# A change to a kernel

A Trainium2 kernel in raw Bass. Each change is traced through the code before it is run; then its result is given, and at the end why.

## The inputs

From the reference program:

~~~python
D_MODEL = 1024
BATCH = 1
SEQ = 256
DEPTH = 2
CHUNK = 64
N_MIXERS = 2
NORM_EPS = 1e-6
ATTN_HEADS = 16
ATTN_KV_HEADS = 4
ATTN_HEAD_DIM = 64
ATTN_GROUP = ATTN_HEADS // ATTN_KV_HEADS
ATTN_WINDOW = 128
WINDOW_CHUNKS = ATTN_WINDOW // CHUNK
ROPE_THETA = 10000.0
ATTN_IN_DIM = (ATTN_HEADS + 2 * ATTN_KV_HEADS) * ATTN_HEAD_DIM
HGRN_HEADS = 8
HGRN_KEY_DIM = D_MODEL // HGRN_HEADS
HGRN_VAL_DIM = D_MODEL // HGRN_HEADS
HGRN_IN_DIM = 4 * D_MODEL
PEER_HEADS = 8
PEER_N_KEYS = 128
PEER_N_EXPERTS = PEER_N_KEYS * PEER_N_KEYS
PEER_TOPK = 16
PEER_QUERY_DIM = 256
PEER_HALF = PEER_QUERY_DIM // 2
PEER_BLOCK = 128
N_ATTN_LAYERS = (DEPTH + N_MIXERS - 1) // N_MIXERS
N_HGRN_LAYERS = DEPTH // N_MIXERS
kernel_name = "hybrid_swa_hgrn2_peer_trunk"
_drawn_inputs = setup_inputs
def setup_inputs(seed: int = 0) -> dict:
    key = jax.random.key(seed)
    ks = jax.random.split(key, 16)
    f32 = jnp.float32
    nrm = lambda k, shape, scale: jax.random.normal(k, shape, f32) * scale
    return {
        'x': nrm(ks[0], (BATCH, SEQ, D_MODEL), 1.0),
        'mixer_norm': 1.0 + nrm(ks[1], (DEPTH, D_MODEL), 0.01),
        'attn_w_in': nrm(ks[2], (N_ATTN_LAYERS, D_MODEL, ATTN_IN_DIM), D_MODEL ** -0.5),
        'attn_sinks': nrm(ks[3], (N_ATTN_LAYERS, ATTN_HEADS), 0.5),
        'attn_w_out': nrm(ks[4], (N_ATTN_LAYERS, ATTN_HEADS * ATTN_HEAD_DIM, D_MODEL), (ATTN_HEADS * ATTN_HEAD_DIM) ** -0.5),
        'hgrn_w_in': nrm(ks[5], (N_HGRN_LAYERS, D_MODEL, HGRN_IN_DIM), D_MODEL ** -0.5),
        'hgrn_lb_raw': nrm(ks[6], (N_HGRN_LAYERS, HGRN_HEADS * HGRN_KEY_DIM), 0.5),
        'hgrn_out_norm': 1.0 + nrm(ks[7], (N_HGRN_LAYERS, HGRN_VAL_DIM), 0.01),
        'hgrn_w_out': nrm(ks[8], (N_HGRN_LAYERS, D_MODEL, D_MODEL), D_MODEL ** -0.5),
        'ffn_norm': 1.0 + nrm(ks[9], (DEPTH, D_MODEL), 0.01),
        'peer_w_q': nrm(ks[10], (DEPTH, D_MODEL, PEER_HEADS * PEER_QUERY_DIM), D_MODEL ** -0.5),
        'peer_sub_keys': nrm(ks[11], (DEPTH, PEER_HEADS, 2, PEER_N_KEYS, PEER_HALF), PEER_HALF ** -0.5),
        'peer_u': nrm(ks[12], (DEPTH, PEER_N_EXPERTS, D_MODEL), D_MODEL ** -0.5),
        'peer_v': nrm(ks[13], (DEPTH, PEER_N_EXPERTS, D_MODEL), D_MODEL ** -0.5),
        'final_norm': 1.0 + nrm(ks[14], (D_MODEL,), 0.01),
    }
def setup_inputs(seed=0):
    import zlib
    import numpy as np
    out = dict(_drawn_inputs(seed))
    spreads = {}
    factors = {'mixer_norm': 6.552,
     'attn_sinks': 8.0,
     'hgrn_out_norm': 42.442,
     'ffn_norm': 25.16,
     'peer_sub_keys': 2.669,
     'peer_u': 2.932,
     'final_norm': 33.047}
    for name, (base, spread) in spreads.items():
        noise = np.random.default_rng([zlib.crc32(name.encode()), seed]).standard_normal(out[name].shape)
        drawn = base * np.exp(spread * noise) if base else spread * noise
        out[name] = __import__('jax').numpy.asarray(drawn.astype(out[name].dtype))
    for name, factor in factors.items():
        out[name] = (out[name] * factor).astype(out[name].dtype)
    return out
~~~

## The kernel

This version passes the check below. Parts that the changes do not touch are left out, as marked.

~~~python
from contextlib import ExitStack
import numpy as np
import concourse.bass as bass
from concourse import mybir
F32 = mybir.dt.float32
U32 = mybir.dt.uint32
ALU = mybir.AluOpType
ACT = mybir.ActivationFunctionType
AX = mybir.AxisListType.X
P = 128
TILES = 2
D = 1024
KT = D // P
EPS = 1e-6
HALF = 512
ITERS = 4
GQ, HD = 4, 64
QK = (GQ + 1) * HD
AW = (GQ + 2) * HD
AIN = KT * AW
# ... lines 21 to 25 left out
PH, KEYS, TOPK = 8, 128, 16
# ... lines 27 to 29 left out
RING = 8
DIAGS = 4
PER = PH * TOPK
# ... lines 33 to 39 stand in the diff
ROUTE_PE = (103, 105, 0, 16, 40)
# ... lines 41 to 57 left out
    return ap.rearrange("p (n w) -> p n w", n=n)
# ... lines 59 to 65 stand in the diff
            return ctx.enter_context(nc.sbuf_tensor(name, shape, dtype))
        def ps(name, shape):
            return ctx.enter_context(nc.psum_tensor(name, shape, F32))
        def sem(name):
            return ctx.enter_context(nc.semaphore(name))
        ring = sb("ring", [P, RING * 2 * D])
        wmix = sb("wmix", [P, 2, 5 * D])
# ... lines 73 to 80 stand in the diff
        amask = sb("amask", [P, 128 + 192])
# ... lines 82 to 93 left out
        rstd = sb("rstd", [P, 1])
# ... lines 95 to 121 left out
        def part(words):
            at[0] += words
            assert at[0] <= MIX
            return mix[:, at[0] - words:at[0]]
        rot_c = part(QK)
        rot_s = part(QK)
# ... lines 128 to 134 stand in the diff
        pT = part(GQ * 2 * P)
# ... lines 136 to 157 left out
        acc = ps("acc", [P, D])
        y = ps("y", [P, D])
        rbank = ps("rbank", [P, HALF])
        ab = ps("ab", [P, 2, HALF])
# ... lines 162 to 172 stand in the diff
        slot_in = [sem(f"slot_in{k}") for k in range(RING)]
        out_done = sem("out_done")
# ... lines 175 to 184 stand in the diff
        a_o, a_on_ready, a_oT_ps, a_oT_ready = sem("a_o"), sem("a_on_ready"), sem("a_oT_ps"), sem("a_oT_ready")
        a_outproj = sem("a_outproj")
        h_proj, h_act, h_gs, h_odd = sem("h_proj"), sem("h_act"), sem("h_gs"), sem("h_odd")
        h_factors, h_score, h_scT = sem("h_factors"), sem("h_score"), sem("h_scT")
        h_o, h_sq, h_ims, h_rstd = sem("h_o"), sem("h_sq"), sem("h_ims"), sem("h_rstd")
        h_on_ready, h_oT_ps, h_oT_ready = sem("h_on_ready"), sem("h_oT_ps"), sem("h_oT_ready")
        h_outproj = sem("h_outproj")
        r_proj, r_qT, r_score, r_top = sem("r_proj"), sem("r_qT"), sem("r_score"), sem("r_top")
        r_done, r_gate, g_shift, g_exp = sem("r_done"), sem("r_gate"), sem("g_shift"), sem("g_exp")
        ROPE = ((cos_t[:], cos), (sin_t[:], sin))
        EARLY = ((amask[:], masks_attn), (sink_t[:], sinks.to_broadcast([P, 4 * GQ])))
        LATE = ((lbr[:], lb_raw), (iota16[:], iota_in.to_broadcast([P, TOPK])), (hmask[:], masks_hgrn),
                (ogain[:], out_gain.to_broadcast([P, P])))
# ... lines 198 to 206 stand in the diff
            return ring[:, k * 2 * D + D:(k + 1) * 2 * D]
        def own_tile(p):
            return p % 2
        def norm_at(p, tail):
            return 2 * p + 2 + tail
        def evacuations(p):
            return 2 * p + 1
        def banks0(g):
            return (ab[:, 0], ab[:, 1], cbank[:]) if g % 2 == 0 else (acc[:, 0:HALF], acc[:, HALF:D], rbank[:])
# ... lines 216 to 223 left out
        def unit_phase(p, unit):
            return p + 1 if unit < 2 else p
# ... lines 226 to 245 stand in the diff
            def load_hgrn_out(tile, i):
                n = tile * ITERS + i
# ... lines 248 to 261 stand in the diff
                    r = q - HEAD - HGRN_PERIOD * i
# ... lines 263 to 265 left out
                    to = (1, 0) if last else (tile, i + 1)
# ... lines 267 to 270 left out
                    elif r == 37:
                        load_hgrn_out(*to)
# ... lines 273 to 317 stand in the diff
                        hgrn_loads(p, q)
# ... lines 319 to 326 stand in the diff
        @block.gpsimd
        def _(pool):
# ... lines 329 to 339 stand in the diff
                    out=ring[:, k * 2 * D:(k + 1) * 2 * D], out_offset=None, in_=experts,
# ... lines 341 to 343 left out
        def _(act):
            link = InOrder(act, act_done)
            def copy(to, of, scale=1.0):
                return act.activation(to, of, ACT.Copy, scale=scale)
            def norm_squares(k, tile):
                act.activation(xn[:, tile], h[:, tile], ACT.Square, accum_out=ss[:]).then_inc(ss_ready, 1)
            def norm_sqrt(k):
                act.wait_ge(ims_ready, k + 1)
                act.activation(rstd[:], ims[:], ACT.Sqrt).then_inc(rstd_ready, 1)
# ... lines 353 to 355 left out
            def norm_xT(k, side):
                act.wait_ge(xT_ps, 2 * k + 1)
                copy(xTs[:, side, 0:4], ab[:, 0].rearrange("p (k t) -> p k t", k=4)).then_inc(xT_act, 1)
# ... lines 359 to 364 left out
            def v0(g):
                act.wait_ge(a_proj, g + 1)
                copy(vA[:, g], banks0(g)[0][:, QK:AW]).then_inc(a_v, 1)
            def qk0(g):
                act.wait_ge(a_qkT_ps, g + 1)
                copy(kA[:, g], banks0(g)[1][:, 2 * P:3 * P])
                copy(qkT[:, g % 2], banks0(g)[1][:, 0:3 * P]).then_inc(a_qkT, 1)
            def exp0(g):
                side = sm[:, g % 2 * HALF:(g % 2 + 1) * HALF]
                exps(g, P, lambda c: bands(side, GQ)[:, c], lambda c: bands(side, GQ)[:, c])
            def pT0(g):
                act.wait_ge(a_pT_ps, g + 1)
                copy(pT[:, g % 2 * HALF:(g % 2 + 1) * HALF], banks0(g)[1]).then_inc(a_pT_act, 1)
# ... lines 378 to 389 stand in the diff
                    w = 192
                    if i == 0:
                        act.wait_ge(cleared, 1)
                    exps(n, w, lambda g: bands(sm[:, 0:GQ * w], GQ)[:, g], lambda g: bands(prob, GQ)[:, g, 2 * P - w:2 * P])
                elif r == 17:
                    act.wait_ge(a_pT_ps, ITERS + 2 * i + 1)
                    copy(pT[:, 0:HALF], ab[:, 1]).then_inc(a_pT_act, 1)
                elif r == 22:
                    act.wait_ge(a_oT_ps, n + 1)
                    copy(a_oT[:, n % 2], cbank[:, 256:512]).then_inc(a_oT_ready, 1)
            def hgrn(tile, i, r):
# ... lines 401 to 421 left out
                elif r == 32:
                    act.wait_ge(h_oT_ps, n + 1)
                    copy(h_oT, cbank[:, 0:256]).then_inc(h_oT_ready, 1)
            def route_copy(p, unit):
# ... lines 426 to 428 left out
                copy(rqT[:, cols], bands(rbank_of(u)[:], RHC)[:, cols]).then_inc(r_qT, 1)
# ... lines 430 to 434 left out
            def foreground(n):
# ... lines 436 to 443 left out
                    act.wait_ge(slots_free, n - DIAGS + 1)
# ... lines 445 to 460 stand in the diff
                for unit in range(2, UNITS):
# ... lines 462 to 465 left out
                if p == 3:
# ... lines 467 to 473 stand in the diff
                    act.wait_ge(h_ready, evacuations(p) + 1)
# ... lines 475 to 479 left out
                for unit in range(2):
                    if q == ROUTE_PE[unit] + 2:
                        route_copy(p, unit)
# ... lines 483 to 495 stand in the diff
            exp0(0)
# ... lines 497 to 510 left out
            pT0(3)
# ... lines 512 to 524 stand in the diff
                    foreground(p * PER + q)
                    beside(p, q)
            act.wait_ge(h_ready, evacuations(PHASES) - 1)
# ... lines 528 to 530 left out
        def _(dve):
            link = InOrder(dve, dve_done)
            def norm_ims(k):
# ... lines 534 to 550 stand in the diff
                dve.tensor_tensor(bands(rot_c, GQ + 1), qk, c.broadcast_to([P, GQ + 1, HD]), ALU.mult)
                dve.tensor_tensor(bands(rot_s, GQ + 1)[:, :, 0:32], qk[:, :, 32:64], sn[:, :, 0:32].broadcast_to(heads), ALU.mult)
                link(dve.tensor_tensor(bands(rot_s, GQ + 1)[:, :, 32:64], qk[:, :, 0:32], sn[:, :, 32:64].broadcast_to(heads), ALU.mult))
            def rotated(n):
                to = rqk[:, n % 2]
                dve.tensor_tensor(to[:, 0:QK], rot_c, rot_s, ALU.add)
                dve.tensor_tensor(to[:, QK:QK + HD], rot_c[:, QK - HD:QK], rot_s[:, QK - HD:QK], ALU.add).then_inc(a_rope, 1)
            def shifts(n, i, source):
# ... lines 559 to 563 left out
                dve.tensor_scalar(nm[:, g2], mxs[:, g2], -1.0, None, ALU.mult).then_inc(a_nm, 1)
# ... lines 565 to 569 left out
            def weigh(n, bank):
                dve.wait_ge(a_o, n + 1)
                dve.tensor_tensor(bands(a_on[:, n % 2], GQ), bands(bank[:, 0:GQ * HD], GQ),
                                  rden[:, n % 2].unsqueeze(2).broadcast_to([P, GQ, HD]), ALU.mult).then_inc(a_on_ready, 1)
# ... lines 574 to 576 left out
            def mask0(g):
                dve.wait_ge(a_score, g + 1)
                side = bands(sm[:, g % 2 * HALF:(g % 2 + 1) * HALF], GQ)
# ... lines 580 to 584 left out
            def attention(i, r):
# ... lines 586 to 592 stand in the diff
                    dve.wait_ge(a_score, n + 1)
                    for half, bank in ((0, ab[:, 1]), (1, cbank[:])):
                        last = dve.scalar_tensor_tensor(
                            bands(sm[:, 0:GQ * w], GQ)[:, half:GQ:2], bands(bank[:, 0:2 * w], 2),
                            HD ** -0.5, amask[:, 128:320].unsqueeze(1).broadcast_to([P, 2, w]), ALU.mult, ALU.add)
                    link(last)
                elif r == 14:
                    shifts(n, i, bands(sm[:, 0:GQ * w], GQ))
                elif r == 16:
                    denominators(n)
                elif r == 18:
                    dve.wait_ge(a_pT_ps, ITERS + 2 * i + 2)
                    dve.tensor_copy(pT[:, HALF:D], cbank[:]).then_inc(a_pT_dve, 1)
                elif r == 20:
                    weigh(n, cbank[:])
            def produce(level):
                to = kq[:, level % 2]
                if level == 1:
                    dve.tensor_tensor(to[:, 2 * P:4 * P], hq, pre, ALU.mult).then_inc(h_factors, 1)
                else:
                    dve.tensor_tensor(to, hkq, sufpre, ALU.mult).then_inc(h_factors, 1)
# ... lines 614 to 621 left out
            def consume(tile, i, level):
                dve.wait_ge(h_score, levels_before(tile, i) + level + 1)
                side = (cbank[:], ab[:, 1])[level % 2][:, 0:256]
# ... lines 625 to 664 left out
            def top(u, c):
                if c == scored(u).start:
                    dve.wait_ge(r_score, u + 1)
                source = rbank_of(u)[:, c * KEYS:(c + 1) * KEYS]
# ... lines 669 to 709 left out
            def compare(u):
# ... lines 711 to 714 left out
                to, shape = grid_of(u)
                link(dve.tensor_tensor(to, cabf[:, hs].rearrange("p h c k -> p (h c k)").unsqueeze(2).broadcast_to(shape),
                                       iota16[:].unsqueeze(1).broadcast_to(shape), ALU.is_equal))
            def pick(u):
                cs = scored(u)
                to = picks[:, cs].rearrange("p c (k a) -> p c k a", a=TOPK)
                link(dve.tensor_tensor(to, to, sif[:, cs].unsqueeze(2).broadcast_to([P, cs.stop - cs.start, TOPK, TOPK]), ALU.mult))
            def choose(u):
                hs = heads_of(u)
                p, count = u // UNITS, hs.stop - hs.start
                to, _ = grid_of(u)
# ... lines 726 to 730 left out
            def gates(u):
# ... lines 732 to 737 left out
                dve.tensor_tensor(gate[:, own_tile(p), here].rearrange("p (h k) -> p h k", k=TOPK), ge[:, hs],
                                  ginv[:, hs].unsqueeze(2).broadcast_to([P, count, TOPK]), ALU.mult).then_inc(r_gate, count)
# ... lines 740 to 756 left out
            def route_head(u, t):
# ... lines 758 to 768 left out
                    choose(u)
# ... lines 770 to 776 stand in the diff
            def beside(p, q):
                tile = 1 - own_tile(p)
# ... lines 779 to 790 stand in the diff
                    dve.wait_ge(lb_exp, 1)
# ... lines 792 to 794 left out
                    dve.tensor_scalar(one_lb[:], lb[:], -1.0, 1.0, ALU.mult, ALU.add).then_inc(lb_ready, 1)
# ... lines 796 to 798 left out
                if p == 3:
# ... lines 800 to 806 stand in the diff
                    if p == 0:
                        dve.wait_ge(a_outproj, 2 * ITERS)
                    else:
                        dve.wait_ge(h_outproj, p * ITERS)
                    add_up(tile, y[:])
                    if p == 0:
                        link(dve.memset(scT, 0.0))
# ... lines 814 to 830 stand in the diff
            denominators(0)
# ... lines 832 to 841 left out
            denominators(3)
# ... lines 843 to 851 stand in the diff
            for t in range(6):
# ... lines 853 to 859 left out
                    beside(p, q)
# ... lines 861 to 879 stand in the diff
                pe.wait_ge(a_rope, n + 1)
# ... lines 881 to 883 left out
            def project_out(n, c, j, w):
                last = nc.tensor.matmul(y[:, j * HALF:(j + 1) * HALF], a_oT[:, n % 2, c * P:(c + 1) * P],
                                        w[:, c * D + j * HALF:c * D + (j + 1) * HALF], start=n % ITERS == 0 and c == 0, stop=True,
                                        skip_group_check=True)
# ... lines 888 to 899 stand in the diff
                transpose_qk(g, banks0(g)[1])
# ... lines 901 to 909 left out
            def pt0(g):
                pe.wait_ge(a_exp, g + 1)
                side = sm[:, g % 2 * HALF:(g % 2 + 1) * HALF]
# ... lines 913 to 926 left out
            def out0(g):
                pe.wait_ge(a_oT_ready, g + 1)
                pe.wait_ge(wout0_in[g], 16)
                for c in range(2):
                    for j in range(2):
                        project_out(g, c, j, wout0(g))
# ... lines 933 to 948 stand in the diff
                    for g in range(GQ):
# ... lines 950 to 952 left out
                        at_ = g // 2 * w
# ... lines 954 to 956 left out
                elif r in (16, 17):
                    pe.wait_ge(a_exp, n + 1)
                    bank = (ab[:, 1], cbank)[r - 16]
                    for g in range(2 * (r - 16), 2 * (r - 16) + 2):
                        for b in range(2):
                            to = (g % 2 * 2 + b) * P
                            last = nc.tensor.transpose(bank[:, to:to + P], prob[:, (g * 2 + b) * P:(g * 2 + b + 1) * P], ident[:])
                    last.then_inc(a_pT_ps, 1)
                elif r == 19:
                    pe.wait_ge(a_pT_act, n + 1)
                    pe.wait_ge(a_pT_dve, i + 1)
# ... lines 968 to 982 stand in the diff
                    pe.wait_ge(whgrn_in[j], 16 * (n + 1))
# ... lines 984 to 991 left out
                else:
                    ks = (range(0, 3), range(3, 6), range(6, 8))[s - 4]
# ... lines 994 to 997 left out
            def scores(tile, i, level):
                pe.wait_ge(h_factors, levels_before(tile, i) + level + 1)
                if level == 1:
                    pe.wait_ge(h_gs, tile * ITERS + i + 1)
# ... lines 1002 to 1007 left out
            def hgrn(tile, i, r):
# ... lines 1009 to 1015 left out
                elif r == 26:
# ... lines 1017 to 1020 left out
                    for j in range(HH):
                        own = slice(j * P, (j + 1) * P)
                        to = cbank[:, 256 + j * P:256 + (j + 1) * P]
# ... lines 1024 to 1046 left out
                if c == scored(u).stop - 1 and ks[-1] == KT - 1:
                    last.then_inc(r_proj, 1)
# ... lines 1049 to 1058 stand in the diff
                pe.wait_ge(r_qT, u + 1)
                cs = scored(u)
                for c in range(cs.start, cs.stop):
                    last = nc.tensor.matmul(rbank_of(u)[:, c * KEYS:(c + 1) * KEYS], rqT[:, c],
# ... lines 1063 to 1069 stand in the diff
                for j in range(2):
                    last = nc.tensor.matmul(acc[:, j * HALF:(j + 1) * HALF], diag[:, n % DIAGS], v_rows(k)[:, j * HALF:(j + 1) * HALF],
                                            start=n % PER == 0, stop=True, skip_group_check=True)
# ... lines 1073 to 1084 stand in the diff
                        route_begin(u)
# ... lines 1086 to 1089 left out
                if p == 3:
# ... lines 1091 to 1101 stand in the diff
                        route_begin(u)
                    if 0 <= s < 2:
                        route_project(u, 2 * unit + s, range(KT))
# ... lines 1105 to 1119 stand in the diff
            s0(0)
# ... lines 1121 to 1142 left out
            out0(2)
# ... lines 1144 to 1158 stand in the diff
                        foreground(p * PER + q - 1)
                    beside(p, q)
            foreground(PHASES * PER - 1)
def shape_constants():
# ... lines 1163 to 1166 left out
    cos = np.concatenate([c, c], 1).reshape(TILES, P, HD).transpose(1, 0, 2)
    sin = np.concatenate([-s, s], 1).reshape(TILES, P, HD).transpose(1, 0, 2)
# ... lines 1169 to 1182 left out
def lay_out(a):
# ... lines 1184 to 1187 left out
    attn_in = np.stack([rows_by_partition(np.concatenate(
        [q[:, g * 256:(g + 1) * 256], k[:, g * 64:(g + 1) * 64], v[:, g * 64:(g + 1) * 64]], 1)).reshape(P, -1) for g in range(4)])
    attn_out = a["attn_w_out"][0].reshape(4, 2, P, D).transpose(0, 2, 1, 3).reshape(4, P, 2 * D)
# ... lines 1191 to 1193 left out
    wq = a["peer_w_q"].reshape(2, KT, P, ITERS, RHC, P).transpose(0, 3, 2, 1, 4, 5).reshape(2 * ITERS, P, -1)
# ... lines 1195 to 1207 stand in the diff
    from concourse.bass_utils import run_bass_kernel_spmd
# ... lines 1209 to 1216 left out
~~~

## The check

Each version is built for the chip and then run in the instruction-level simulator with its race detector on. The run must end, and the outputs must be finite and agree with the reference within bounds. A version can fail by a data race, a semaphore race, a deadlock, NaN or inf, wrong values, a read of memory that it has not written, or a refusal by the build. The simulator fills memory that was never written with NaN and refuses most reads of bytes that still belong to an earlier tile.

## Change 1, to the kernel above

~~~diff
--- before.py
+++ after.py
@@ -33,7 +33,8 @@
 PHASES = 4
 LOWEST = -3.4e38
 HEAD = 8
-ATTN_PERIOD = 20
+ATTN_HEAD = -6
+ATTN_PERIOD = 16
 HGRN_PERIOD = 17
 MIXED = 96
 UNITS = 5
@@ -59,7 +60,7 @@
 def levels_before(tile, i):
     per = LEVELS + 1
     return i * per if tile == 0 else ITERS * per + i * (per + 1)
-def trunk(nc, x, cos, sin, masks_attn, masks_hgrn, ident_in, iota_in, gains, sinks, lb_raw, out_gain,
+def trunk(nc, x, cos, sin, masks_attn, masks_hgrn, ident_in, iota_in, gains, mixer_gain, sinks, lb_raw, out_gain,
           attn_in, attn_out, hgrn_in, hgrn_out, route_w, experts, out):
     with ExitStack() as ctx:
         def sb(name, shape, dtype=F32):
@@ -73,8 +74,9 @@
         wroute = sb("wroute", [P, (KT + 1) * RHC * P])
         h = sb("h", [P, TILES, D])
         xn = sb("xn", [P, TILES, D])
-        xTs = sb("xTs", [P, 2, KT, P])
-        gain = sb("gain", [P, 2, D])
+        xTs = sb("xTs", [P, 3, KT, P])
+        gain = sb("gain", [P, D])
+        gainT = sb("gainT", [P, 2, KT])
         ident = sb("ident", [P, P])
         cos_t = sb("cos_t", [P, TILES, HD])
         sin_t = sb("sin_t", [P, TILES, HD])
@@ -128,7 +130,6 @@
         rqk = bands(part(2 * (QK + HD)), 2)
         qkT = bands(part(2 * 3 * P), 2)
         vA = bands(part(ITERS * HD), ITERS)
-        v_cur = part(HD)
         kA = bands(part(ITERS * P), ITERS)
         sm = part(2 * HALF)
         prob = part(GQ * 2 * P)
@@ -162,11 +163,10 @@
         cbank = ps("cbank", [P, HALF])
         x0_in, x1_in, ident_sem = sem("x0_in"), sem("x1_in"), sem("ident_sem")
         rope_in, early_in, late_in = sem("rope_in"), sem("early_in"), sem("late_in")
-        gain_in = [sem("gain_in0"), sem("gain_in1")]
+        gain_in, gainT_in = sem("gain_in"), sem("gainT_in")
         wattn0_in = [sem(f"wattn0_in{g}") for g in range(ITERS)]
+        wattn0_rest = sem("wattn0_rest")
         wout0_in = [sem(f"wout0_in{g}") for g in range(ITERS)]
-        wattn_in = [sem("wattn_in0"), sem("wattn_in1")]
-        wout_in = [sem("wout_in0"), sem("wout_in1")]
         whgrn_in = [sem("whgrn_in0"), sem("whgrn_in1")]
         whgrn_out_in = sem("whgrn_out_in")
         wroute_in = sem("wroute_in")
@@ -175,10 +175,11 @@
         dve_done, act_done = sem("dve_done"), sem("act_done")
         h_ready, ss_ready, ims_ready, rstd_ready = sem("h_ready"), sem("ss_ready"), sem("ims_ready"), sem("rstd_ready")
         norm_done = sem("norm_done")
-        xT_ps, xT_act, xT_dve = sem("xT_ps"), sem("xT_act"), sem("xT_dve")
+        xT_ps, xT_act, xT_dve, xT_mix = sem("xT_ps"), sem("xT_act"), sem("xT_dve"), sem("xT_mix")
         lb_zero, lb_exp, lb_ready = sem("lb_zero"), sem("lb_exp"), sem("lb_ready")
         cleared, warm_ready = sem("cleared"), sem("warm_ready")
         dots_ready, diag_ready, slots_free = sem("dots_ready"), sem("diag_ready"), sem("slots_free")
+        a_stash = sem("a_stash")
         a_proj, a_v, a_rope, a_qkT_ps, a_qkT = sem("a_proj"), sem("a_v"), sem("a_rope"), sem("a_qkT_ps"), sem("a_qkT")
         a_score, a_nm, a_exp = sem("a_score"), sem("a_nm"), sem("a_exp")
         a_pT_ps, a_pT_act, a_pT_dve = sem("a_pT_ps"), sem("a_pT_act"), sem("a_pT_dve")
@@ -198,9 +199,17 @@
         def win0(g):
             return ring[:, g * AIN:(g + 1) * AIN]
         def wout0(g):
-            if g < 2:
-                return ring[:, 4 * AIN + g * 2 * D:4 * AIN + (g + 1) * 2 * D]
-            return wmix[:, 1, (g - 2) * 2 * D:(g - 1) * 2 * D]
+            return wmix[:, g // 2, g % 2 * 2 * D:(g % 2 + 1) * 2 * D]
+        def stash(g):
+            return wmix[:, g // 2, 4 * D + g % 2 * AW:4 * D + (g % 2 + 1) * AW]
+        def slot_of(n):
+            return (n + 6) % RING
+        def pair_at(p, at_):
+            return at_ if p % 2 == 0 else (3, 0, 1, 2)[at_]
+        def route_loads(p, at_):
+            return 7 * (p // 2) + (at_ + 1 if p % 2 == 0 else 4 + at_)
+        def ring_groups(k):
+            return (1, 2, 2, 3, 4, 4)[k]
         def u_rows(k):
             return ring[:, k * 2 * D:k * 2 * D + D]
         def v_rows(k):
@@ -226,20 +235,10 @@
         block = ctx.enter_context(nc.Block())
         @block.sync
         def _(sp):
-            def load_attn_in(i):
-                if i == 1:
-                    sp.wait_ge(a_outproj, ITERS)
-                elif i >= 2:
-                    sp.wait_ge(a_proj, ITERS + i - 1)
-                sp.dma_start(wmix[:, i % 2, 0:AIN], attn_in[i]).then_inc(wattn_in[i % 2], 16)
-            def load_attn_out(i):
-                if i >= 2:
-                    sp.wait_ge(a_outproj, ITERS + i - 1)
-                sp.dma_start(wmix[:, i % 2, AIN:5 * D], attn_out[i]).then_inc(wout_in[i % 2], 16)
             def load_hgrn_in(tile, i, j):
                 n = (tile * ITERS + i) * 2 + j
                 if n < 2:
-                    sp.wait_ge(a_outproj, 2 * ITERS - 1 + j)
+                    sp.wait_ge(a_outproj, ITERS + 2 + 2 * j)
                 else:
                     sp.wait_ge(h_proj, n - 1)
                 sp.dma_start(wmix[:, j, 0:HIN], hgrn_in[i * 2 + j]).then_inc(whgrn_in[j], 16)
@@ -248,14 +247,14 @@
                 if n > 0:
                     sp.wait_ge(h_outproj, n)
                 sp.dma_start(wmix[:, :, HIN:5 * D], hgrn_out[i]).then_inc(whgrn_out_in, 16)
-            def load_route(p, pair):
-                if p or pair:
-                    sp.wait_ge(r_score, p * UNITS + (0, 2, 3, 4)[pair])
-                sp.dma_start(wroute[:], route_w[(p // 2) * ITERS + pair]).then_inc(wroute_in, 16)
-            def load_gain(slot, row, after):
+            def load_route(p, at_):
+                if p or at_:
+                    sp.wait_ge(r_score, p * UNITS + (0, 2, 3, 4)[at_])
+                sp.dma_start(wroute[:], route_w[(p // 2) * ITERS + pair_at(p, at_)]).then_inc(wroute_in, 16)
+            def load_gain(row, after):
                 if after:
                     sp.wait_ge(norm_done, after)
-                sp.dma_start(gain[:, slot], gains[row:row + 1].to_broadcast([P, D])).then_inc(gain_in[slot], 16)
+                sp.dma_start(gain[:], gains[row:row + 1].to_broadcast([P, D])).then_inc(gain_in, 16)
             def hgrn_loads(p, q):
                 tile = 1 - own_tile(p)
                 for i in range(ITERS):
@@ -273,45 +272,38 @@
             sp.dma_start(h[:, 0], x[0]).then_inc(x0_in, 16)
             for to, of in ROPE:
                 sp.dma_start(to, of).then_inc(rope_in, 16)
-            load_gain(0, 0, 0)
-            sp.dma_start(win0(0), attn_in[0]).then_inc(wattn0_in[0], 16)
+            half = AIN // 2
+            sp.dma_start(win0(0)[:, 0:half], attn_in[0][:, 0:half]).then_inc(wattn0_in[0], 16)
+            sp.dma_start(win0(0)[:, half:AIN], attn_in[0][:, half:AIN]).then_inc(wattn0_rest, 16)
+            sp.dma_start(h[:, 1], x[1]).then_inc(x1_in, 16)
+            sp.wait_ge(x0_in, 16)
             sp.dma_start(win0(1), attn_in[1]).then_inc(wattn0_in[1], 16)
+            sp.wait_ge(wattn0_rest, 16)
             sp.dma_start(win0(2), attn_in[2]).then_inc(wattn0_in[2], 16)
-            sp.dma_start(wout0(0), attn_out[0]).then_inc(wout0_in[0], 16)
+            sp.wait_ge(wattn0_in[1], 16)
             sp.dma_start(win0(3), attn_in[3]).then_inc(wattn0_in[3], 16)
-            for g in range(1, ITERS):
+            sp.wait_ge(wattn0_in[2], 16)
+            for g in range(ITERS):
                 sp.dma_start(wout0(g), attn_out[g]).then_inc(wout0_in[g], 16)
-            load_gain(1, 2, 0)
             load_route(0, 0)
-            sp.dma_start(h[:, 1], x[1]).then_inc(x1_in, 16)
+            load_gain(2, 0)
             for to, of in LATE:
                 sp.dma_start(to, of).then_inc(late_in, 16)
-            load_attn_in(0)
-            load_attn_out(0)
-            load_attn_in(1)
-            load_attn_out(1)
             load_route(0, 1)
             for p in range(PHASES):
                 for q in range(PER):
-                    if q == 5 and p in (0, 2):
-                        load_gain(0, (1, 0, 4)[p], norm_at(p, 0) + 1)
                     if q == 10:
                         load_route(p, 2)
                     elif q == 26:
                         load_route(p, 3)
-                    elif q == 50 and p < 3:
+                    elif q == 50 and p == 1:
                         load_route(p + 1, 0)
                     elif q == 109 and p < 3:
                         load_route(p + 1, 1)
                     if p == 0:
-                        for i in (2, 3):
-                            if q == HEAD + ATTN_PERIOD * (i - 2) + 8:
-                                load_attn_in(i)
-                            elif q == HEAD + ATTN_PERIOD * (i - 2) + 27:
-                                load_attn_out(i)
-                        if q == 75:
+                        if q == 37:
                             load_hgrn_in(0, 0, 0)
-                        elif q == 96:
+                        elif q == 69:
                             load_hgrn_in(0, 0, 1)
                             load_hgrn_out(0, 0)
                     elif p < 3:
@@ -319,8 +311,8 @@
                     if p == 3 and q == 5:
                         sp.wait_ge(norm_done, norm_at(3, 0) + 1)
                         sp.dma_start(out[0], xn[:, 0]).then_inc(out_done, 16)
-                    if q == 100 and p == 0:
-                        load_gain(1, 3, norm_at(0, 1) + 1)
+                    if q == 100 and p in (0, 2):
+                        load_gain((3, 0, 4)[p], norm_at(p, 1) + 1)
             sp.wait_ge(norm_done, norm_at(3, 1) + 1)
             sp.dma_start(out[1], xn[:, 1]).then_inc(out_done, 16)
             sp.wait_ge(out_done, 16 * TILES)
@@ -329,11 +321,11 @@
             pool.memset(warm[:], 1.0).then_inc(warm_ready, 1)
             pool.memset(prob, 0.0).then_inc(cleared, 1)
             for n in range(PHASES * PER):
-                tile, q, k = own_tile(n // PER), n % PER, n % RING
+                tile, q, k = own_tile(n // PER), n % PER, slot_of(n)
                 if n % TOPK == 0:
                     pool.wait_ge(r_done, n // TOPK + 1)
-                if n == 0:
-                    pool.wait_ge(a_outproj, ITERS)
+                if n < RING and k < 6:
+                    pool.wait_ge(a_proj, ITERS + ring_groups(k))
                 if n >= RING:
                     pool.wait_ge(slots_free, n - RING + 1)
                 pool.indirect_dma_start(
@@ -378,12 +370,12 @@
             def oT0(g):
                 act.wait_ge(a_oT_ps, g + 1)
                 copy(a_oT[:, g % 2], banks0(g)[2][:, 256:512]).then_inc(a_oT_ready, 1)
+            def stash_qkv(g):
+                act.wait_ge(a_proj, ITERS + g + 1)
+                copy(stash(g), acc[:, g % 2 * HALF:g % 2 * HALF + AW]).then_inc(a_stash, 1)
             def attention(i, r):
                 n = ITERS + i
-                if r == 8:
-                    act.wait_ge(a_proj, n + 1)
-                    copy(v_cur, ab[:, 0, QK:AW]).then_inc(a_v, 1)
-                elif r == 11:
+                if r == 11:
                     act.wait_ge(a_qkT_ps, n + 1)
                     copy(qkT[:, n % 2], ab[:, 1, 0:3 * P]).then_inc(a_qkT, 1)
                 elif r == 15:
@@ -445,16 +437,11 @@
                 copy(diag[:, n % DIAGS], ident[:], scale=coef[:, k:k + 1]).then_inc(diag_ready, 1)
             def beside(p, q):
                 tile = 1 - own_tile(p)
-                if q == 2:
-                    if p:
-                        act.wait_ge(h_ready, evacuations(p))
-                    else:
-                        act.wait_ge(x1_in, 16)
+                if q == 2 and p:
+                    act.wait_ge(h_ready, evacuations(p))
                     norm_squares(norm_at(p, 0), tile)
-                elif q == 3:
+                elif q == 3 and p:
                     norm_sqrt(norm_at(p, 0))
-                elif q == 6 and p < 3:
-                    norm_xT(norm_at(p, 0), 0)
                 elif q == 91 and p == 0:
                     act.wait_ge(lb_zero, 1)
                     act.activation(lbe[:], lbp[:], ACT.Exp).then_inc(lb_exp, 1)
@@ -467,7 +454,7 @@
                     return
                 for i in range(ITERS):
                     if p == 0:
-                        attention(i, q - HEAD - ATTN_PERIOD * i)
+                        attention(i, q - ATTN_HEAD - ATTN_PERIOD * i)
                     else:
                         hgrn(tile, i, q - HEAD - HGRN_PERIOD * i)
                 if q == MIXED + 1:
@@ -483,13 +470,16 @@
                     elif q == ROUTE_EXP[unit]:
                         route_exp(p, unit)
             act.dma_start(ident[:], ident_in).then_inc(ident_sem, 16)
+            act.dma_start(gainT[:], mixer_gain).then_inc(gainT_in, 16)
             for to, of in EARLY:
                 act.dma_start(to, of).then_inc(early_in, 16)
             warm_table(0)
             act.wait_ge(x0_in, 16)
             norm_squares(0, 0)
             norm_sqrt(0)
-            norm_xT(0, 0)
+            act.wait_ge(x1_in, 16)
+            norm_squares(1, 1)
+            norm_sqrt(1)
             v0(0)
             qk0(0)
             v0(1)
@@ -512,13 +502,16 @@
             warm_table(1)
             oT0(3)
             act.wait_ge(h_ready, 1)
-            norm_squares(1, 0)
-            norm_sqrt(1)
-            norm_xT(1, 1)
+            norm_squares(2, 0)
+            norm_sqrt(2)
+            norm_xT(2, 1)
             for unit in range(2):
                 route_copy(-1, unit)
+            stash_qkv(0)
             for unit in range(2):
                 route_exp(-1, unit)
+            for g in range(1, ITERS):
+                stash_qkv(g)
             for p in range(PHASES):
                 link.restart()
                 for q in range(PER):
@@ -534,17 +527,28 @@
                 dve.wait_ge(ss_ready, k + 1)
                 link(dve.tensor_scalar(ms[:], ss[:], 1.0 / D, EPS, ALU.mult, ALU.add))
                 dve.reciprocal(ims[:], ms[:]).then_inc(ims_ready, 1)
-            def norm_scale(k, tile, slot, loads):
-                dve.wait_ge(gain_in[slot], 16 * loads)
+            def norm_scale(k, tile, loads):
+                dve.wait_ge(gain_in, 16 * loads)
                 dve.wait_ge(rstd_ready, k + 1)
-                dve.scalar_tensor_tensor(xn[:, tile], h[:, tile], rstd[:], gain[:, slot], ALU.mult, ALU.mult).then_inc(norm_done, 1)
+                dve.scalar_tensor_tensor(xn[:, tile], h[:, tile], rstd[:], gain[:], ALU.mult, ALU.mult).then_inc(norm_done, 1)
+            def norm_plain(k, tile):
+                dve.wait_ge(rstd_ready, k + 1)
+                dve.tensor_scalar(xn[:, tile], h[:, tile], rstd[:], None, ALU.mult).then_inc(norm_done, 1)
+            def gained(k, side, layer, half, source):
+                dve.wait_ge(xT_ps, 2 * k + half + 1)
+                ks = slice(4 * half, 4 * half + 4)
+                dve.tensor_tensor(xTs[:, side, ks], source.rearrange("p (k t) -> p k t", k=4),
+                                  gainT[:, layer, ks].unsqueeze(2).broadcast_to([P, 4, P]), ALU.mult).then_inc(xT_mix, 1)
             def norm_xT(k, side):
                 dve.wait_ge(xT_ps, 2 * k + 2)
                 dve.tensor_copy(xTs[:, side, 4:8], ab[:, 1].rearrange("p (k t) -> p k t", k=4)).then_inc(xT_dve, 1)
             def add_up(tile, bank):
                 dve.tensor_tensor(h[:, tile], h[:, tile], bank, ALU.add).then_inc(h_ready, 1)
             def rotate(n, tile, bank):
-                dve.wait_ge(a_v, n + 1)
+                if tile == 0:
+                    dve.wait_ge(a_v, n + 1)
+                else:
+                    dve.wait_ge(a_stash, n - ITERS + 1)
                 qk = bands(bank[:, 0:QK], GQ + 1)
                 heads = [P, GQ + 1, HD // 2]
                 c, sn = cos_t[:, tile].unsqueeze(1), sin_t[:, tile].unsqueeze(1)
@@ -586,7 +590,7 @@
                 n = ITERS + i
                 w = 192
                 if r == 8:
-                    rotate(n, 1, ab[:, 0])
+                    rotate(n, 1, stash(i))
                 elif r == 9:
                     rotated(n)
                 elif r == 13:
@@ -770,7 +774,7 @@
                 else:
                     gates(u)
             def foreground(n):
-                tile, k = own_tile(n // PER), n % RING
+                tile, k = own_tile(n // PER), slot_of(n)
                 dve.wait_ge(slot_in[k], 16 * (n // RING + 1))
                 dve.tensor_tensor_reduce(out=u_rows(k), in0=u_rows(k), in1=xn[:, tile], scale=1.0, scalar=0.0,
                                          op0=ALU.mult, op1=ALU.add, accum_out=dots[:, n % TOPK:n % TOPK + 1]).then_inc(dots_ready, 1)
@@ -779,12 +783,14 @@
                 if q == 1 and p:
                     dve.wait_ge(slots_free, p * PER)
                     add_up(tile, acc[:])
-                elif q == 3:
+                elif q == 3 and p:
                     norm_ims(norm_at(p, 0))
-                elif q == 4:
-                    norm_scale(norm_at(p, 0), tile, 0, (1, 2, 2, 3)[p])
-                elif q == 7 and p < 3:
-                    norm_xT(norm_at(p, 0), 0)
+                elif q == 4 and p == 3:
+                    norm_scale(norm_at(p, 0), tile, 3)
+                elif q == 4 and p:
+                    norm_plain(norm_at(p, 0), tile)
+                elif q in (6, 7) and p in (1, 2):
+                    gained(norm_at(p, 0), 0, 1, q - 6, ab[:, q - 6])
                 if p == 0 and q == 90:
                     dve.tensor_tensor(lbp[:], lbr[:], lbr[:], ALU.subtract).then_inc(lb_zero, 1)
                 elif p == 0 and q == 92:
@@ -800,7 +806,7 @@
                     return
                 for i in range(ITERS):
                     if p == 0:
-                        attention(i, q - HEAD - ATTN_PERIOD * i)
+                        attention(i, q - ATTN_HEAD - ATTN_PERIOD * i)
                     else:
                         hgrn(tile, i, q - HEAD - HGRN_PERIOD * i)
                 if q == MIXED:
@@ -814,17 +820,23 @@
                 elif q == MIXED + 2:
                     norm_ims(norm_at(p, 1))
                 elif q == MIXED + 3:
-                    norm_scale(norm_at(p, 1), tile, 1, (1, 2, 2)[p])
+                    norm_scale(norm_at(p, 1), tile, (1, 2, 2)[p])
                 elif q == MIXED + 6:
                     norm_xT(norm_at(p, 1), 1)
                 for unit in range(2):
                     if q in HEAD_DVE[unit]:
                         route_head((p + 1) * UNITS + unit, HEAD_DVE[unit].index(q))
             norm_ims(0)
-            norm_scale(0, 0, 0, 1)
-            norm_xT(0, 0)
+            norm_plain(0, 0)
+            dve.wait_ge(gainT_in, 16)
+            gained(0, 0, 0, 0, ab[:, 0])
+            gained(0, 0, 0, 1, ab[:, 1])
+            norm_ims(1)
+            norm_plain(1, 1)
             dve.wait_ge(rope_in, 16 * len(ROPE))
             rope0(0)
+            gained(1, 2, 0, 0, y[:, 0:HALF])
+            gained(1, 2, 0, 1, y[:, HALF:D])
             dve.wait_ge(early_in, 16 * len(EARLY))
             mask0(0)
             rope0(1)
@@ -843,9 +855,9 @@
             weigh(3, banks0(3)[2])
             dve.wait_ge(a_outproj, ITERS)
             add_up(0, y[:])
-            norm_ims(1)
-            norm_scale(1, 0, 1, 1)
-            norm_xT(1, 1)
+            norm_ims(2)
+            norm_scale(2, 0, 1)
+            norm_xT(2, 1)
             dve.wait_ge(late_in, 16 * len(LATE))
             for t in range(6):
                 route_head(0, t)
@@ -861,19 +873,19 @@
             dve.wait_ge(slots_free, PHASES * PER)
             add_up(1, acc[:])
             norm_ims(norm_at(3, 1))
-            norm_scale(norm_at(3, 1), 1, 0, 3)
+            norm_scale(norm_at(3, 1), 1, 3)
         @block.tensor
         def _(pe):
-            def transposes(k, tile, half):
+            def transposes(k, tile, half, to):
                 if half == 0:
                     pe.wait_ge(norm_done, k + 1)
                 for c in range(4):
                     at_ = (half * 4 + c) * P
-                    last = nc.tensor.transpose(ab[:, half, c * P:(c + 1) * P], xn[:, tile, at_:at_ + P], ident[:])
+                    last = nc.tensor.transpose(to[:, c * P:(c + 1) * P], xn[:, tile, at_:at_ + P], ident[:])
                 last.then_inc(xT_ps, 1)
-            def project_qkv(to, w, ks):
+            def project_qkv(to, side, w, ks):
                 for k in ks:
-                    last = nc.tensor.matmul(to[:, 0:AW], xTs[:, 0, k], w[:, k * AW:(k + 1) * AW], start=k == 0, stop=k == KT - 1)
+                    last = nc.tensor.matmul(to[:, 0:AW], xTs[:, side, k], w[:, k * AW:(k + 1) * AW], start=k == 0, stop=k == KT - 1)
                 if ks[-1] == KT - 1:
                     last.then_inc(a_proj, 1)
             def transpose_qk(n, bank):
@@ -888,12 +900,23 @@
                 if c == 1 and j == 1:
                     last.then_inc(a_outproj, 1)
             def p0(g, part_):
-                if part_ == 0:
+                if g == 0:
+                    pe.wait_ge(xT_mix, part_ + 1)
+                    pe.wait_ge((wattn0_in[0], wattn0_rest)[part_], 16)
+                elif part_ == 0:
                     pe.wait_ge(wattn0_in[g], 16)
                     if g >= 2:
                         pe.wait_ge(a_v, g - 1)
                         pe.wait_ge(a_rope, g - 1)
-                project_qkv(banks0(g)[0], win0(g), range(part_ * 4, part_ * 4 + 4))
+                project_qkv(banks0(g)[0], 0, win0(g), range(part_ * 4, part_ * 4 + 4))
+            def ahead(g, ks):
+                if ks[0] == 0:
+                    if g == 0:
+                        pe.wait_ge(xT_mix, 4)
+                        pe.wait_ge(a_rope, ITERS)
+                    elif g >= 2:
+                        pe.wait_ge(a_stash, g - 1)
+                project_qkv(acc[:, g % 2 * HALF:(g % 2 + 1) * HALF], 2, win0(g), ks)
             def t0(g):
                 if g >= 2:
                     pe.wait_ge(a_pT_act, g - 1)
@@ -933,16 +956,7 @@
             def attention(i, r):
                 n = ITERS + i
                 w = 192
-                if 0 <= r < KT:
-                    if r == 0:
-                        pe.wait_ge(wattn_in[i % 2], 16 * (i // 2 + 1))
-                        if i > 0:
-                            pe.wait_ge(a_v, n)
-                            pe.wait_ge(a_rope, n)
-                    project_qkv(ab[:, 0], wmix[:, i % 2, 0:AIN], range(r, r + 1))
-                elif r == 10:
-                    if i == 0:
-                        pe.wait_ge(xT_dve, norm_at(0, 0) + 1)
+                if r == 10:
                     transpose_qk(n, ab[:, 1])
                 elif r == 12:
                     pe.wait_ge(a_qkT, n + 1)
@@ -968,15 +982,14 @@
                     for g in range(GQ):
                         to = cbank[:, g * HD:(g + 1) * HD]
                         nc.tensor.matmul(to, pT[:, g * 2 * P:(g * 2 + 1) * P], vA[:, i], start=True, stop=False)
-                        last = nc.tensor.matmul(to, pT[:, (g * 2 + 1) * P:(g * 2 + 2) * P], v_cur, start=False, stop=True)
+                        last = nc.tensor.matmul(to, pT[:, (g * 2 + 1) * P:(g * 2 + 2) * P], stash(i)[:, QK:AW], start=False, stop=True)
                     last.then_inc(a_o, 1)
                 elif r == 21:
                     ot(n, cbank)
                 elif 23 <= r < 27:
                     if r == 23:
                         pe.wait_ge(a_oT_ready, n + 1)
-                        pe.wait_ge(wout_in[i % 2], 16 * (i // 2 + 1))
-                    project_out(n, (r - 23) // 2, (r - 23) % 2, wmix[:, i % 2, AIN:5 * D])
+                    project_out(n, (r - 23) // 2, (r - 23) % 2, wout0(i))
             def project(n, j, s):
                 w = wmix[:, j, 0:HIN].rearrange("p (k c) -> p k c", k=KT)
                 if s == 0:
@@ -1049,10 +1062,10 @@
             def route_begin(u):
                 p, unit = u // UNITS, u % UNITS
                 if unit != 1:
-                    pe.wait_ge(wroute_in, 16 * (4 * p + max(unit - 1, 0) + 1))
+                    pe.wait_ge(wroute_in, 16 * route_loads(p, max(unit - 1, 0)))
                 if unit == 0:
-                    pe.wait_ge(xT_act, norm_at(p - 1, 1) + 1)
-                    pe.wait_ge(xT_dve, norm_at(p - 1, 1) + 1)
+                    pe.wait_ge(xT_act, p + 1)
+                    pe.wait_ge(xT_dve, p + 1)
                 if u > 0 and unit != 1:
                     pe.wait_ge(r_top, u)
             def route_scores(u):
@@ -1063,7 +1076,7 @@
                                             wroute[:, (KT * RHC + c) * P:(KT * RHC + c + 1) * P], start=True, stop=True)
                 last.then_inc(r_score, 1)
             def foreground(n):
-                p, k = n // PER, n % RING
+                p, k = n // PER, slot_of(n)
                 pe.wait_ge(diag_ready, n + 1)
                 if n % PER == 0 and p:
                     pe.wait_ge(h_ready, evacuations(p))
@@ -1073,12 +1086,11 @@
                 last.then_inc(slots_free, 1)
             def beside(p, q):
                 tile = 1 - own_tile(p)
-                if p < 3:
+                if p in (1, 2):
                     if q in (5, 6):
-                        transposes(norm_at(p, 0), tile, q - 5)
+                        transposes(norm_at(p, 0), tile, q - 5, ab[:, q - 5])
                     elif q == HEAD:
-                        pe.wait_ge(xT_act, norm_at(p, 0) + 1)
-                        pe.wait_ge(xT_dve, norm_at(p, 0) + 1)
+                        pe.wait_ge(xT_mix, 2 * p + 4)
                 for unit in range(2, UNITS):
                     u, s = p * UNITS + unit, q - ROUTE_PE[unit]
                     if s == 0:
@@ -1091,11 +1103,11 @@
                     return
                 for i in range(ITERS):
                     if p == 0:
-                        attention(i, q - HEAD - ATTN_PERIOD * i)
+                        attention(i, q - ATTN_HEAD - ATTN_PERIOD * i)
                     else:
                         hgrn(tile, i, q - HEAD - HGRN_PERIOD * i)
                 if q in (MIXED + 4, MIXED + 5):
-                    transposes(norm_at(p, 1), tile, q - MIXED - 4)
+                    transposes(norm_at(p, 1), tile, q - MIXED - 4, ab[:, q - MIXED - 4])
                 for unit in range(2):
                     u, s = (p + 1) * UNITS + unit, q - ROUTE_PE[unit]
                     if s == 0:
@@ -1105,15 +1117,15 @@
                     elif q == ROUTE_SCORE[unit]:
                         route_scores(u)
             pe.wait_ge(cleared, 1)
-            for _ in range(4):
+            for _ in range(7):
                 nc.tensor.matmul(rbank[:], prob[:, 0:P], prob[:, 0:HALF], start=True, stop=True)
             pe.wait_ge(ident_sem, 16)
-            transposes(0, 0, 0)
-            transposes(0, 0, 1)
-            pe.wait_ge(xT_act, 1)
-            pe.wait_ge(xT_dve, 1)
+            transposes(0, 0, 0, ab[:, 0])
+            transposes(0, 0, 1, ab[:, 1])
             p0(0, 0)
             p0(0, 1)
+            transposes(1, 1, 0, y[:, 0:HALF])
+            transposes(1, 1, 1, y[:, HALF:D])
             p0(1, 0)
             t0(0)
             p0(1, 1)
@@ -1144,15 +1156,19 @@
             o0(3)
             ot(3, banks0(3)[2])
             out0(3)
-            transposes(1, 0, 0)
-            transposes(1, 0, 1)
+            ahead(0, range(0, 6))
+            transposes(2, 0, 0, ab[:, 0])
+            transposes(2, 0, 1, ab[:, 1])
             route_begin(0)
             for c in range(2):
                 route_project(0, c, range(KT))
             route_scores(0)
             for c in range(2, 4):
                 route_project(1, c, range(KT))
+            ahead(0, range(6, KT))
             route_scores(1)
+            for g in range(1, ITERS):
+                ahead(g, range(KT))
             for p in range(PHASES):
                 for q in range(PER):
                     if p or q:
@@ -1195,13 +1211,14 @@
     keys = a["peer_sub_keys"].reshape(2, ITERS, RHC, KEYS, P).transpose(0, 1, 4, 2, 3).reshape(2 * ITERS, P, -1)
     return {
         "x": a["x"].reshape(TILES, P, D),
+        "mixer_gain": a["mixer_norm"].reshape(2, KT, P).transpose(2, 0, 1),
         "gains": np.concatenate([a["mixer_norm"], a["ffn_norm"], a["final_norm"][None]]),
         "sinks": a["attn_sinks"], "lb_raw": a["hgrn_lb_raw"][0].reshape(8, P).T, "out_gain": a["hgrn_out_norm"],
         "attn_in": attn_in, "attn_out": attn_out, "hgrn_in": hgrn_in, "hgrn_out": hgrn_out,
         "route_w": np.concatenate([wq, keys], 2),
         "experts": np.concatenate([a["peer_u"], a["peer_v"]], 2).reshape(2 * EXPERTS, 2 * D),
     }
-_ORDER = ["x", "cos", "sin", "masks_attn", "masks_hgrn", "ident_in", "iota_in", "gains", "sinks", "lb_raw", "out_gain",
+_ORDER = ["x", "cos", "sin", "masks_attn", "masks_hgrn", "ident_in", "iota_in", "gains", "mixer_gain", "sinks", "lb_raw", "out_gain",
           "attn_in", "attn_out", "hgrn_in", "hgrn_out", "route_w", "experts"]
 def kernel(**inputs):
     import concourse.bacc as bacc
~~~

### Trace

1. Hunks in order.
- Constants: `ATTN_HEAD = -6`, `ATTN_PERIOD = 16`.
- `trunk` gains `mixer_gain`.
- SBUF: `xTs` gets a third side, `gain` shrinks to one row, `gainT` [P,2,KT] is new, and `v_cur` is gone.
- Semaphores: `gain_in` single; `gainT_in`, `wattn0_rest`, `xT_mix`, `a_stash` new; `wattn_in`, `wout_in` removed.
- Helpers: `wout0` moves to `wmix[0:4D]`, `stash` to `wmix[4D:]`; `slot_of`, `pair_at`, `route_loads`, `ring_groups` are new.
- SP: new load order, seven route loads per two phases, gain loads at q=100.
- Pool: per-slot `a_proj` waits.
- ACT: `stash_qkv`, early norm 1, ffn norm becomes k=2.
- DVE: `norm_plain`, `gained`, `rotate` from the stash.
- PE: `ahead` projects tile 1 into `acc`; transposes of tile 1 go to `y`; seven warm matmuls.
- Host: `mixer_gain` in the dict and in `_ORDER`.

2. Space. `xTs` grows 4096 bytes per partition, `gain` shrinks 4096, `gainT` adds 64. The total cannot be formed, because the mix size is left out. Growth is 64 bytes. The semaphore count drops by one net (four removed, three added, the gain pair exchanged).

3. Norm counts. Norms now run k=0 (tile 0), 1 (tile 1), 2 (tile 0, ffn), then `norm_at(0,1)`=3, 4, 5, ... up to 9. Phase 0 no longer performs norm 2 in its head (`q == 3 and p`), and the prologue does it. Transposes give `xT_ps` 2, 4, 6, 8, then 10 at k=4, so `2 * k + half + 1` = 9, 10 fits. `norm_done` stays k+1.

4. Does the early norm 1 trample `ss`, `ims` or `rstd`? ACT writes `ss` again only after `norm_sqrt(0)` waited `ims_ready` 1, set after `ms` was read. DVE rewrites `ims` after `norm_plain(0,0)` waited `rstd_ready` 1. ACT rewrites `rstd` after `ims_ready` 2, which follows `norm_plain(0,0)` in the DVE's strict FIFO. `h[:,1]` is covered by `x1_in`. The three cells hold.

5. Does the gain reach the right channel? `gained` multiplies the transposed chunk k, partition p, by `gainT[p, layer, k]`. The host gives `reshape(2, KT, P).transpose(2, 0, 1)`, so the entry is channel 128k+p, as in the transpose. Layer 0 is used for attention and layer 1 for p=1,2. One PSUM input, one SBUF input and an fp32 SBUF output are legal. `gainT_in` is awaited before the first use. `_ORDER` and the `trunk` signature place `mixer_gain` alike.

6. `xT_mix`: prologue 1, 2, 3, 4; p=1 gives 5, 6; p=2 gives 7, 8. PE waits `2 * p + 4` = 6 and 8 before the HGRN loop at `HEAD`. `xT_act` and `xT_dve` are now incremented only by ffn norms: 1 in the prologue, p+2 in phase p's tail. `route_begin` for phase p waits p+1, so 1, 2, 3, 4. These agree.

7. Gain rows. Load 1 is row 2, used by k=2 and 3. Load 2 is row 3 after `norm_done` 4, used by k=5, 7. Load 3 is row 4 after `norm_done` 8, used by 8 and 9. With `(1,2,2)[p]` and 3 in the calls, no load overwrites a row still wanted.

8. Route weights. Loads: (0,0),(0,1),(0,2),(0,3) = 1..4; (1,1),(1,2),(1,3) = 5..7; (2,0)..(2,3) = 8..11; (3,1)..(3,3) = 12..14. `route_loads(1,0)`=4, (1,3)=7, (2,0)=8, (3,0)=11, (3,3)=14. Phase 1 units 0 and 1 reuse pair 3, still in `wroute`, since (1,1) waits `r_score` 7. Does using pair order 3,0,1,2 give wrong heads? Weights and keys travel together in `route_w`, and the PEER output sums over all heads, so only summation order changes.

9. Ring. AIN = 8·384 = 3072 words, so four windows fill 12288 words, exactly slots 0-5. Slots 6 and 7 take n=0 and 1 without an `a_proj` wait; `wout0` no longer lives there. Slot 1 (2048..4096) spans g 0,1 → 2; slot 3 (6144..8192) is g 2 → 3; slot 4 (8192..10240) spans g 2,3 → 4. Each entry of `(1, 2, 2, 3, 4, 4)` is right. n=8 returns to slot 6 with `slot_in` 32 and `slots_free` 1; n=511 gives slot 5, count 64·16. Pool, DVE and PE all use `slot_of`.

10. `ahead`. Target `acc` low for g=0, 2 and high for 1, 3. At g=0, earlier readers of `acc` low are v0(3) and the rotation of g=3; `a_rope` 4 covers DVE, and `rotate` waited on `a_v`. `acc` high was last read by `pT0(3)`, awaited before `o0(3)`. g=2 waits `a_stash` 1, g=3 waits 2. The group of g=0 stays open across transposes into `ab` and route work in `rbank_of`, whose definition is left out; its slices of a 512-wide bank beside named `rbank` give no sign of `acc`. Later, `foreground(0)` writes `acc` after `diag_ready` 1, which ACT raises after `stash_qkv(3)`.

11. Could the prologue deadlock? ACT does `route_copy` 0, 1, then `stash_qkv(0)`, which needs `a_proj` 5. PE issues `ahead(0, range(6, KT))` after route projections, before `route_scores(1)`. `ahead(3)` needs `stash_qkv(1)`, behind `route_exp`; those depend on scores 0 and 1, already issued on PE. In the head, PE waits `norm_done` 2 after both p0(0) parts, while DVE has done gained(0) by then. No cycle shows.

12. `y` as a transpose target: gained(1) reads it on DVE. The first write after is out0(0), which needs `a_oT_ready` 1, from ACT, from PE, from DVE `weigh(0)`, later in DVE order than gained. That chain is closed.

13. Attention in phase 0. i=0 has r=6 at q=0, so r=8 falls on q=2, PE r=10 on q=4. i=3 has r=26 at q=68, before the q=96 `add_up`. At overlap, r=24..26 of i meets 8..10 of i+1: `project_out` reads `a_oT[n % 2]` and writes `y`, while the next uses `rot`, `rqk` and `ab[:,1]`, last read at r=18 at the latest. `transpose_qk(4)` into `ab[:,1]` waits `a_rope` 5, and DVE's `norm_xT(2,1)` read precedes it. `a_v` stops at 4 and no printed wait asks for more.

14. Stash against reload. HGRN loads write `wmix[:,0]` after `a_outproj` 6 (i=0,1 finished with `wout0(0)`, `wout0(1)`) and `wmix[:,1]` after 8. `load_hgrn_out` covers the stash columns and follows the wait for 8 on SP. PE's read of `stash(i)[:, QK:AW]` follows `a_stash` through DVE's `rotate` and `a_rope`. SP's waits at q=37 and 69 depend on nothing issued later by SP.

15. Is cbank free at the earlier q=6/7 scores? They follow `a_rope` 5, so all DVE prologue work is finished. Hidden `rbank_of` and the prologue head loops leave a small doubt.

16. Weighing: no fault was met. The riskiest new access is the reuse of `acc` by `ahead`, closed by `pe.wait_ge(a_rope, ITERS)`, `pe.wait_ge(a_stash, g - 1)` and the `diag_ready` order. The forecast is a pass.

Verdict before the run: it passes the check (chance of passing: 85 in 100).

### Result

The version passed the check. It also gave the right result on a Trainium2 chip.

## Why change 1 passed

A near version failed with a semaphore race:

~~~text
SemaphoreRace: PE (I-9570) waits for semaphore $108 wattn0_in0 >= 16, which can be met by SP (I-55) (incremented it to 16) and also by SP (I-56) (incremented it to 32): on hardware the wait may pass after either.
~~~

From that version to this one:

~~~diff
--- before.py
+++ after.py
@@ -166,4 +166,5 @@
         gain_in, gainT_in = sem("gain_in"), sem("gainT_in")
         wattn0_in = [sem(f"wattn0_in{g}") for g in range(ITERS)]
+        wattn0_rest = sem("wattn0_rest")
         wout0_in = [sem(f"wout0_in{g}") for g in range(ITERS)]
         whgrn_in = [sem("whgrn_in0"), sem("whgrn_in1")]
@@ -274,9 +275,9 @@
             half = AIN // 2
             sp.dma_start(win0(0)[:, 0:half], attn_in[0][:, 0:half]).then_inc(wattn0_in[0], 16)
-            sp.dma_start(win0(0)[:, half:AIN], attn_in[0][:, half:AIN]).then_inc(wattn0_in[0], 16)
+            sp.dma_start(win0(0)[:, half:AIN], attn_in[0][:, half:AIN]).then_inc(wattn0_rest, 16)
             sp.dma_start(h[:, 1], x[1]).then_inc(x1_in, 16)
             sp.wait_ge(x0_in, 16)
             sp.dma_start(win0(1), attn_in[1]).then_inc(wattn0_in[1], 16)
-            sp.wait_ge(wattn0_in[0], 32)
+            sp.wait_ge(wattn0_rest, 16)
             sp.dma_start(win0(2), attn_in[2]).then_inc(wattn0_in[2], 16)
             sp.wait_ge(wattn0_in[1], 16)
@@ -902,5 +903,5 @@
                 if g == 0:
                     pe.wait_ge(xT_mix, part_ + 1)
-                    pe.wait_ge(wattn0_in[0], 16 * (part_ + 1))
+                    pe.wait_ge((wattn0_in[0], wattn0_rest)[part_], 16)
                 elif part_ == 0:
                     pe.wait_ge(wattn0_in[g], 16)
@@ -1123,5 +1124,4 @@
             transposes(0, 0, 1, ab[:, 1])
             p0(0, 0)
-            pe.wait_ge(xT_mix, 2)
             p0(0, 1)
             transposes(1, 1, 0, y[:, 0:HALF])
~~~

The easiest place to break was the new split of attention window 0. `sp` issues two back-to-back DMAs, for `win0(0)[:, 0:half]` and `win0(0)[:, half:AIN]`, and PE starts on the first half while the second may still be in flight.

The passing version gives each half its own semaphore. `p0` waits `(wattn0_in[0], wattn0_rest)[part_]` for 16, and each semaphore has one DMA of 16 behind it.

The near version put both increments on `wattn0_in[0]`. Its message names PE (I-9570) waiting for 16, which SP (I-55) or SP (I-56) can meet. These are the two half loads, with nothing ordering their completions.

The DMA page of the Trainium skill gives the same rule. The engines' increments arrive separately, so two DMAs in flight on one semaphore can reach 16 before the first has fully landed. A chip run of the near version is not run.

The near diff also drops `pe.wait_ge(xT_mix, 2)`, which `xT_mix, part_ + 1` inside `p0` repeats. Other risks hold by printed lines: `ring_groups(k)` guards ring slots 0 to 5, `a_stash` guards the reuse of `acc` by `ahead` at g=2 and 3, and `a_outproj` at 6 and 8 guards the two `wmix` halves.

The trace in hindsight. Steps 9, 10 and 14 carried the pass with the ring slots, `acc` and `wmix` reuse. The gap is the split load: step 1 lists `wattn0_rest`, but no later step tests the two half loads against the waits in `p0`, where the near version broke. Step 10's `awaited before o0(3)`, step 12's chain through `weigh(0)` and step 14's column split (`HIN` is not printed) rest on left-out lines. The pass settles, for the simulator, step 15's doubt about `rbank_of` and the prologue, and step 2's unformed space total. The chip run separately gave the right result.

To carry over. When one DMA is split so that a consumer can start on the first part, check that each part has its own semaphore, or that the later part's increments are ordered after the wait or after the first part's increments, because otherwise a wait for 16 on a shared one can be met by increments of the later part.
